# A change to a kernel

A Trainium2 kernel in raw Bass. Each change is traced through the code before it is run; then its result is given, and at the end why.

## The inputs

From the reference program:

~~~python
D_MODEL = 1024
BATCH = 1
SEQ = 256
DEPTH = 1
MOBA_HEADS = 8
HEAD_DIM = 64
MOBA_WIDTH = MOBA_HEADS * HEAD_DIM
MOBA_BLOCK = 256
MOBA_TOPK = 3
MOBA_Q_CHUNK = 32
ROPE_THETA = 500000.0
ROPE_DIM = HEAD_DIM // 4
RWKV_HEADS = 8
RWKV_WIDTH = RWKV_HEADS * HEAD_DIM
RWKV_DECAY_LORA = 64
RWKV_AAA_LORA = 64
RWKV_GATE_LORA = 128
RWKV_SHIFT_WIDTH = 3 * RWKV_WIDTH + RWKV_DECAY_LORA + RWKV_AAA_LORA + RWKV_GATE_LORA
GN_EPS = 64e-5
IN_SIZES = (MOBA_WIDTH, MOBA_WIDTH, MOBA_WIDTH, RWKV_SHIFT_WIDTH, 2 * D_MODEL)
IN_WIDTH = sum(IN_SIZES)
PEER_HEADS = 8
PEER_NKEYS = 128
PEER_EXPERTS = PEER_NKEYS * PEER_NKEYS
PEER_QDIM = 256
PEER_HALF = PEER_QDIM // 2
PEER_TOPK = 16
PEER_CHUNK = 128
RMS_EPS = 1e-6
NEG_INF = -1e30
NSA_HEADS = 8
NSA_KV_HEADS = 2
NSA_GROUP = NSA_HEADS // NSA_KV_HEADS
NSA_HEAD_DIM = 128
CMP_BLOCK = 32
CMP_STRIDE = 16
CMP_HIDDEN = 256
SEL_BLOCK = 64
SEL_TOPK = 16
WINDOW = 512
NSA_Q_BLOCK = 64
MLA_HEADS = 8
MLA_Q_RANK = 384
MLA_KV_RANK = 256
def setup_inputs(seed=0):
    out = dict(first_inputs(seed))
    for name, value in second_inputs(seed + 1).items():
        if name != "x":
            out[name + "_2"] = value
    return out
def setup_inputs(seed=0):
    import zlib
    import numpy as np
    out = dict(_drawn_inputs(seed))
    spreads = {}
    factors = {'b_ada': 3.548,
     'norm1_g': 5.045,
     'q_norm_g': 8.0,
     'k_norm_g': 8.0,
     'rwkv_w2': 6.459,
     'rwkv_k_k': 32.446,
     'rwkv_k_a': 4.026,
     'rwkv_ln_g': 22.42,
     'rwkv_ln_b': 58.282,
     'norm2_g': 3.846,
     'b_ada_2': 3.708,
     'attn_norm_2': 8.0,
     'ffn_norm_2': 14.9,
     'nsa_q_norm_2': 8.0,
     'nsa_kc_norm_2': 91.175,
     'nsa_ks_norm_2': 8.0,
     'nsa_kw_norm_2': 8.0,
     'cmp_k_pe_2': 5.174,
     'mla_cq_norm_2': 8.0,
     'mla_ckv_norm_2': 8.0,
     'mla_q_norm_2': 8.0,
     'mla_k_norm_2': 8.0,
     'b_conv_2': 33.562,
     'cmp_v_pe_2': 6.534}
    for name, (base, spread) in spreads.items():
        noise = np.random.default_rng([zlib.crc32(name.encode()), seed]).standard_normal(out[name].shape)
        drawn = base * np.exp(spread * noise) if base else spread * noise
        out[name] = __import__('jax').numpy.asarray(drawn.astype(out[name].dtype))
    for name, factor in factors.items():
        out[name] = (out[name] * factor).astype(out[name].dtype)
    return out
~~~

## The kernel

This version passes the check below. Parts that the changes do not touch are left out, as marked.

~~~python
from contextlib import ExitStack
import numpy as np
import concourse.bass as bass
from concourse import mybir
F32 = mybir.dt.float32
F32R = mybir.dt.float32r
BF16 = mybir.dt.bfloat16
I32 = mybir.dt.int32
U32 = mybir.dt.uint32
ALU = mybir.AluOpType
ACT = mybir.ActivationFunctionType
AX = mybir.AxisListType.X
P = 128
S = 256
D = 1024
KT = D // P
# ... lines 17 to 25 left out
NK = 128
# ... lines 27 to 37 left out
FIRST = {}
_n = 0
for _name, _count in PHASES:
    FIRST[_name] = _n
    _n += _count
TILES = _n
COUNT = dict(PHASES)
WIDTH = {"uq": 768, "uk": 512, "uv": 512}
COUNT.update(uk=4, uq=6, uv=4)
# ... lines 47 to 51 left out
RING0 = {}
_n = 0
for _name in RINGED:
    RING0[_name] = _n
    _n += COUNT[_name]
SLOTS = 6
BANKS = 3
HSLOTS = 3
SPLIT = ["w_in", "gates1", "wq", "peer", "w_in2", "w_o", "ffn"]
EARLY = 40
# ... lines 62 to 85 left out
KEEP_AT = {n: 128 * i for i, (n, _) in enumerate(KEEP)}
# ... lines 87 to 101 left out
def shape_constants():
    p, f = np.arange(128)[:, None], np.arange(128)[None, :]
    same = (p // 64) == (f // 64)
    keep = [np.eye(128), np.ones((128, 128)), same]
# ... lines 106 to 110 left out
    def rotation(width, half):
        r = np.zeros((128, 128))
        for base in range(0, 128, width):
            for i in range(half):
                r[base + half + i, base + i] = -1.0
                r[base + i, base + half + i] = 1.0
# ... lines 117 to 123 left out
    both = lambda m: np.tile(m[:64, :64], (2, 1))
    one = [*(both(m) for m in (strict, incl, strict, incl)), *(both(m) for m in level), both(level[0].T), both(np.eye(128)), causal, rotation(MD, MD // 8),
           sum_pair, give_pair]
    def table(width):
        half = width // 2
        inv = (np.float32(10000.0) ** (-np.arange(half, dtype=np.float32) * np.float32(2.0) / np.float32(width)))
        ang = np.arange(S, dtype=np.float32)[None, :] * inv.astype(np.float32)[:, None]
        ang = np.tile(ang, (128 // half, 1))
        return [np.cos(ang), np.where(p % width < half, 1.0, -1.0) * np.sin(ang)]
# ... lines 133 to 147 left out
AFTER_WHI = S * NK + 2 * KT * S + HSLOTS * D
# ... lines 149 to 155 left out
def build_layer_pair(nc, a):
    with ExitStack() as ctx:
# ... lines 158 to 180 left out
        sb("arena_middle", [P, S * NK - RAW_AT - 2 * KT * RAW])
# ... lines 182 to 185 left out
        bank = [ctx.enter_context(nc.psum_tensor(f"bank{i}", [P, 512], F32)) for i in range(8)]
        ident, ones, blk64 = (keep[:, KEEP_AT[n]:KEEP_AT[n] + 128] for n in ("ident", "ones", "blk64"))
# ... lines 188 to 205 left out
        rA.update(region(arena, 27136, [("crow", D), ("aring", ASLOTS * D), ("pos", 256)])[0])
# ... lines 207 to 209 left out
        crow = rA["crow"]
# ... lines 211 to 232 left out
        mix1 = r0["AR"][:, 0:2048].rearrange("p (m t) -> p m t", m=KT)
        mixt = r0["AR"][:, 2048:3072].rearrange("p (b k t) -> p b k t", b=2, k=2)
        rB, _ = region(arena, AFTER_WHI, [("crow", D)])
        rB.update(region(arena, 28160, [("aring", (BSLOTS - 1) * D)])[0])
        aringb = [rB["aring"][:, i * D:(i + 1) * D] for i in range(BSLOTS - 1)] + [r0["spare"]]
        att1, _ = region(arena, 28160, [("sm", 768), ("pe", 1152), ("pt", 768), ("mx", 12), ("sm2", 24)])
        G = arena[:, 0:S * NK].rearrange("p (t j) -> p t j", t=S)
        rG, _ = region(arena, S * NK + 2 * KT * S + D, [("A4", 1024), ("B4", 1024)])
# ... lines 241 to 244 left out
        spill = nc.dram_tensor("h_spill", [EARLY, P, S], F32, kind="Internal").ap()
        rG.update(region(xn_flat, 6 * S, [("half", AHALF)])[0])
# ... lines 247 to 306 left out
        landed = [sem(f"landed{i}") for i in range(SLOTS)]
        tile_done = sem("tile_done")
        ring_free = sem("ring_free")
# ... lines 310 to 313 left out
        vdone = sem("vdone")
        gdone = sem("gdone")
        sq_ready, ss_ready, rt_ready, xn_ready = sem("sq_ready"), sem("ss_ready"), sem("rt_ready"), sem("xn_ready")
        crow_loaded, crow_ready = sem("crow_loaded"), sem("crow_ready")
        half_landed, half_free, half_kept = sem("half_landed"), sem("half_free"), sem("half_kept")
        slot_of = lambda n: n % SLOTS
        count_at = lambda n: 16 * (n // SLOTS + 1)
# ... lines 321 to 332 left out
        def blocks(slot, k, width=128, at=0):
            return wring[:, slot, at + k * width:at + (k + 1) * width]
        def ring_tiles(pe, name, body, after=None):
            first, count, ring0 = FIRST[name], COUNT[name], RING0[name]
            def one(slot, bk, landing, ring_n):
                pe.wait_ge(landed[slot], landing)
                if ring_n is not None:
                    pe.wait_ge(ring_free, ring_n)
                body(slot, bank[bk]).then_inc(tile_done, 1)
            rounds = count // SLOTS if count >= 2 * SLOTS else 0
            n = 0
            if rounds and ring0 < BANKS:
                for u in range(SLOTS):
                    free = ring0 + u - BANKS + 1
                    one(slot_of(first + u), (ring0 + u) % BANKS, count_at(first + u), free if free > 0 else None)
                n, rounds = SLOTS, rounds - 1
            if rounds:
                with pe.Fori(0, rounds) as i:
                    for u in range(SLOTS):
                        t = first + n + u
                        one(slot_of(t), (ring0 + n + u) % BANKS, 16 * i + count_at(t),
                            SLOTS * i + (ring0 + n + u - BANKS + 1))
                n += rounds * SLOTS
            for k in range(n, count):
                one(slot_of(first + k), (ring0 + k) % BANKS, count_at(first + k), ring0 + k - BANKS + 1)
                if after:
                    after(k)
        def ring_tiles_split(pe, name, k0=None, k1=None):
            first, ring0 = FIRST[name], RING0[name]
            k0 = SKIP.get(name, 0) if k0 is None else k0
            k1 = COUNT[name] if k1 is None else k1
            def one(k, i=0):
                n = first + k
                pe.wait_ge(lo_ready, SLOTS * i + nth_split[n])
                pe.wait_ge(ring_free, SLOTS * i + (ring0 + k - BANKS + 1))
                split8(pe, bank[(ring0 + k) % BANKS][:, 0:S], n).then_inc(tile_done, 1)
# ... lines 369 to 375 left out
        def act_hi_of(act, name, k):
            n = FIRST[name] + k
            if k < COUNT[name]:
                act_hi(act, n, count_at(n), n - HSLOTS + 1)
        def lo_phase(eng, name, k0=None, k1=None):
            k0 = SKIP.get(name, 0) if k0 is None else k0
            k1 = COUNT[name] if k1 is None else k1
            first, rounds = FIRST[name], (k1 - k0) // SLOTS
# ... lines 384 to 388 left out
        def matmul8(pe, out, slot, x=None):
            x = xn if x is None else x
            for k in range(KT):
                mm = pe.matmul(out, blocks(slot, k), x[:, k, :], start=(k == 0), stop=(k == KT - 1))
            return mm
        hi_ready, lo_ready = sem("hi_ready"), sem("lo_ready")
        x_hi, x_lo = sem("x_hi"), sem("x_lo")
        split_tiles = [FIRST[name] + k for name in SPLIT for k in range(SPLIT2 if name == "w_in2" else COUNT[name])
                       if k >= SKIP.get(name, 0) or (name == "peer" and k < EARLY_SPLIT and k != EARLY_PLAIN)]
        nth_split = {n: i + 1 for i, n in enumerate(split_tiles)}
        def act_hi(act, n, landing, used):
            act.wait_ge(landed[n % SLOTS], landing)
            if used is not None:
                act.wait_ge(tile_done, used)
# ... lines 403 to 427 left out
        def matmul8_tokens(pe, bk, slot, norm=None, width=128):
            for b in range(TT):
                for k in range(KT):
                    if norm is not None and b == 0:
                        pe.wait_ge(xn_ready, KT * norm + k + 1)
                    mm = pe.matmul(bk[:, b * width:(b + 1) * width], xn[:, k, b * 128:(b + 1) * 128],
                                   blocks(slot, k), start=(k == 0), stop=(k == KT - 1))
            return mm
        def tile_wait(eng, name, k):
            eng.wait_ge(tile_done, (MIX_AT[name, k] if (name, k) in MIX_AT else FIRST[name] + k) + 1)
        def ring_bank(name, k):
            return bank[(RING0[name] + k) % BANKS]
        x_scaled = sem("x_scaled")
        NORM_BANK = 4
        def act_square(act, n, m, sq):
            act.activation(sq[:, m, :], hT[:, m, :], ACT.Square).then_inc(sq_ready, 1)
            if n in (1, 3) and m == 1:
                act_table(act, ACT.Sqrt)
        def pe_warm(pe, b, count):
            for _ in range(count):
# ... lines 448 to 454 stand in the diff
                pool.wait_ge(sq_ready, KT * n + m + 1)
# ... lines 456 to 461 stand in the diff
        def norm_sum(pe, n, m, sq):
            pe.wait_ge(sq_ready, KT * n + m + 1)
            mm = pe.matmul(bank[NORM_BANK][:, 0:S], ones, sq[:, m, :], start=(m == 0), stop=(m == KT - 1))
            if m == KT - 1:
                mm.then_inc(ss_ready, 1)
        tables = sem("tables")
        TABLES = [0]
        def act_table(act, function):
            if TABLES[0]:
# ... lines 471 to 473 left out
        def norm_act(act, n, rt):
            act.wait_ge(ss_ready, n + 1)
            act.activation(rt, bank[NORM_BANK][:, 0:S], ACT.Sqrt, scale=1.0 / D, bias=col("eps")).then_inc(rt_ready, 1)
# ... lines 477 to 507 left out
        def split_pair(pe, outs, n, norm):
            for k in range(KT):
                if k % 2 == 0:
                    pe.wait_ge(x_lo, XLO[norm] + k // 2 + 1)
                for i in range(2):
                    mm = three(pe, outs[i], n + i, k, xhi[:, k, :], xlo[:, k, :], k == 0 and (i == 0 or outs[2]),
                               k == KT - 1, skip_group_check=True)
                    if k == KT - 1:
                        mm.then_inc(tile_done, 1)
        nsq = [sq0, rK["sq"].rearrange("p (m t) -> p m t", m=KT), sq3, rF["sq"].rearrange("p (m t) -> p m t", m=KT)]
# ... lines 518 to 532 left out
        def raw_pair(pe, norm, n, outs):
            for k0, k1 in ((0, KT - 2), (KT - 2, KT)):
                for i in range(2):
# ... lines 536 to 539 left out
                    if k1 == KT:
                        mm.then_inc(tile_done, 1)
                    elif i == 0:
                        for m in range(k1, KT):
                            norm_sum(pe, norm, m, nsq[norm])
# ... lines 545 to 548 left out
        def raw_scale(dve, out, bk, rt, add):
            dve.tensor_tensor(out, bk[:, 0:S], rt, ALU.mult)
            return dve.tensor_copy(add, bk[:, S:S + 1])
# ... lines 552 to 587 left out
        def att_pe(pe, jobs, beside=None, between=None):
            def scores(j):
                n, bk = j["n"], score_bank(j)
                if n >= 2:
                    pe.wait_ge(a_max, n - 1)
                for b, (at, w) in enumerate(spans(j)):
                    for i, (q, k) in enumerate(zip(j["q"], j["k"])):
                        mm = pe.matmul(bk[:, at:at + w], q[:, b * 128:(b + 1) * 128], k[:, 0:w],
                                       start=(i == 0), stop=(i == len(j["q"]) - 1))
                mm.then_inc(a_score, 1)
            def turn(j):
# ... lines 599 to 603 left out
                bk = turn_bank(j)
                if j["kind"] == "causal":
                    for k in range(3):
                        mm = pe.transpose(bk[:, k * 128:(k + 1) * 128], p[:, k * 128:(k + 1) * 128], ident)
                else:
                    for b in range(TT):
                        mm = pe.transpose(bk[0:NCMP, b * 128:(b + 1) * 128], p[:, b * NCMP:(b + 1) * NCMP], ident)
# ... lines 611 to 660 left out
        def att_dve(dve, v, jobs, beside=None, outputs_first=False):
# ... lines 662 to 684 left out
            def output(j):
                if j["last"]:
# ... lines 687 to 689 left out
                    else:
                        if j["late"]:
                            dve.wait_ge(ring_free, RING0["late"] + j["late"])
# ... lines 693 to 707 left out
        all_rows, lo, hi = slice(0, 128), slice(0, 64), slice(64, 128)
# ... lines 709 to 719 left out
        def sp_ada(sp):
# ... lines 721 to 723 left out
            def tile(t):
                sp.dma_start(wring[:, t, :], a["w"][t]).then_inc(landed[t], 16)
            sp.dma_start(crow, a["crow"][0:1, :].to_broadcast([P, D])).then_inc(crow_loaded, 16)
# ... lines 727 to 740 left out
        def sp_w_in(sp):
            def tile(t):
                sp.wait_ge(tile_done, t - SLOTS + 1)
                sp.dma_start(wring[:, t % SLOTS, :], a["w"][t]).then_inc(landed[t % SLOTS], 16)
# ... lines 745 to 760 left out
        def sp_layer1_out(sp):
# ... lines 762 to 768 left out
            for j, n in enumerate(range(FIRST["proj"], FIRST["peer"])):
                sp.wait_ge(tile_done, n - SLOTS + 1)
                sp.dma_start(wring[:, n % SLOTS, :], a["w"][n]).then_inc(landed[n % SLOTS], 16)
# ... lines 772 to 774 left out
        def sp_weights(sp, name, skip=0):
            first, count, w = FIRST[name] + skip, COUNT[name] - skip, WIDTH.get(name, D)
            def one(slot, n, freed, w=w):
                sp.wait_ge(tile_done, freed)
                sp.dma_start(wring[:, slot, 0:w], a["w"][n][:, 0:w]).then_inc(landed[slot], 16)
            if name == "mix":
                for kind, t in MIX:
                    n = MIX_AT[kind, t]
                    one(slot_of(n), n, n - SLOTS + 1, WIDTH.get(kind, D))
                return
            rounds = count // SLOTS if count >= 2 * SLOTS else 0
            if rounds:
                with sp.Fori(0, rounds) as i:
                    for u in range(SLOTS):
                        one(slot_of(first + u), SLOTS * i + (first + u), SLOTS * i + (first + u - SLOTS + 1))
            for k in range(rounds * SLOTS, count):
                one(slot_of(first + k), first + k, first + k - SLOTS + 1)
        def sp_peer(sp):
            def tile(n, i=0):
                sp.wait_ge(tile_done, SLOTS * i + (n - SLOTS + 1))
                sp.dma_start(wring[:, n % SLOTS, :], a["w"][SLOTS * i + n]).then_inc(landed[n % SLOTS], 16)
            def half(u, i):
                sp.wait_ge(half_free, 3 * i + (u + 1))
                sp.dma_start(rG["half"], a["ada2"][3 * i + u]).then_inc(half_landed, 16)
# ... lines 799 to 804 left out
            for j in range(EARLY):
                if j < EARLY - 3:
# ... lines 807 to 809 left out
            for j in range(EARLY - 1):
                if j + 3 < EARLY:
                    back(j + 3)
                tile(v_tile(j) + SLOTS)
                if j + 4 in LONE_HALVES:
                    half(LONE_HALVES.index(j + 4), 0)
            first, end, lone = u_tile(EARLY), PEER_ROUNDS - 1, len(LONE_HALVES)
            half(lone, 0)
            with sp.Fori(0, end) as i:
                for u in range(SLOTS):
                    tile(first + SLOTS + u, i)
                    if u % 2:
                        half(lone + u // 2 + 1, i)
# ... lines 823 to 826 left out
        def act_head(act):
            act.wait_ge(crow_loaded, 16)
            act.activation(crow, crow, ACT.Silu).then_inc(crow_ready, 1)
        def dve_ada(dve, n):
            dve.wait_ge(alanded[n % ASLOTS], ada_count(n))
            src = aring[:, n % ASLOTS, :]
            dve.tensor_tensor_reduce(src, src, crow, 1.0, 0.0, ALU.mult, ALU.add, mod[:, n:n + 1]).then_inc(ada_used, 1)
        def dve_head(dve, v):
# ... lines 835 to 850 left out
            dve.wait_ge(crow_ready, 1)
# ... lines 852 to 878 left out
        def pe_w_in(pe):
            for t in range(4):
                pe.wait_ge(landed[t], 16)
# ... lines 882 to 886 left out
            mm.then_inc(tile_done, 4)
# ... lines 888 to 899 left out
        def act_w_in_tile(act, t):
            act_hi_of(act, "w_in", t + 2)
            tile_wait(act, "w_in", t)
            bk = bank[t % BANKS]
# ... lines 904 to 908 left out
        def act_w_in(act):
            for n in (4, 5):
                act_hi(act, n, 16, None)
            act.wait_ge(tile_done, 4)
# ... lines 913 to 1059 left out
        def pe_gates1(pe, n0, n1):
            for n in range(n0, n1):
                t, k = divmod(n, KT)
                tile, r = FIRST["gates1"] + t, RING0["gates1"] + t
                if k == 0:
                    pe.wait_ge(landed[tile % SLOTS], count_at(tile))
                    pe.wait_ge(ring_free, r - BANKS + 1)
# ... lines 1067 to 1073 left out
                if k == KT - 1:
                    mm.then_inc(tile_done, 1)
        def act_gate_hi(act, t):
            if GATE_SPLIT <= t < COUNT["gates1"]:
                n = FIRST["gates1"] + t
                act_hi(act, n, count_at(n), None)
# ... lines 1080 to 1104 left out
        quarters = lambda bk: bk[:, 0:256].rearrange("p (q f) -> p q f", q=PAIRS)
        def act_rwkv(act):
# ... lines 1107 to 1142 left out
            act.dma_start(rB["crow"], a["crow"][0:1, :].to_broadcast([P, D])).then_inc(crow_loaded, 16)
# ... lines 1144 to 1155 left out
        def dve_rwkv(dve, v):
# ... lines 1157 to 1191 left out
            eight = lambda bk: bk[:, :].rearrange("p (u f) -> p u f", u=8)
# ... lines 1193 to 1282 left out
        def pe_rwkv(pe):
# ... lines 1284 to 1315 left out
            for p in range(UN // 2):
# ... lines 1317 to 1319 left out
                bk, bt = bank[3 + p % 2], bank[5 + p % 2]
                for i in range(2):
                    u = 2 * p + i
                    for k in range(2):
                        at = 256 * i + 128 * k
                        for r in (lo, hi):
                            pe.matmul(bk[r, at:at + 128], BKc[r, k, u, :],
# ... lines 1327 to 1333 left out
            for h in range(2):
                if h:
                    pe.wait_ge(u_masked, UN // 2 - 1)
                bk = bank[(7, 3)[h]]
                for i in range(8):
                    u = 8 * h + i
                    for r in (lo, hi):
                        mm = pe.matmul(bk[r, 64 * i:64 * i + 64], ARc[r, u, 0, :], BKc[r, 0, u, :], start=True, stop=True)
                mm.then_inc(t_x, 1)
            def blocks64(bk, n, left, right):
                for i in range(8):
                    u = 8 * (n % 2) + i
                    for r in (lo, hi):
                        mm = pe.matmul(bk[r, 64 * i:64 * i + 64], left[r, u, :], right[r, u, :], start=True, stop=True)
# ... lines 1348 to 1376 left out
            for c in range(NCH):
# ... lines 1378 to 1380 left out
                quarter = lambda bk, q, r: bk[r, 64 * q:64 * q + 64]
# ... lines 1382 to 1424 left out
                mm = pe.matmul(bank[3 + g][:, :], blk64, yb[:, 512 * g:512 * g + 512], start=True, stop=True)
            mm.then_inc(gn_ss, 1)
            pe.wait_ge(bon_in, 1)
            for g in range(2):
                mm = pe.matmul(bank[5 + g][:, :], blk64, rP["rk"][:, 512 * g:512 * g + 512], start=True, stop=True)
            mm.then_inc(bon_ss, 1)
            pe_gates1(pe, AT_END, AT_END + 3)
            pe.wait_ge(gn_in, 1)
            for g in range(2):
# ... lines 1434 to 1450 stand in the diff
                slot, bk = slot_of(first + m), bank[(ring0 + m) % BANKS]
                if half == 0:
                    pe.wait_ge(landed[slot], count_at(first + m))
                    pe.wait_ge(ring_free, ring0 + m - BANKS + 1)
                for k in range(4):
                    mm = pe.matmul(bk[:, half * S:(half + 1) * S], blocks(slot, 4 * half + k), (om, y4)[half][:, k, :],
                                   start=(k == 0), stop=(k == 3))
                if half:
                    mm.then_inc(tile_done, 1)
            for m in range(BANKS):
                part(m, 0)
            pe.wait_ge(rw_out, 1)
            for m in range(BANKS):
                part(m, 1)
            for m in range(BANKS, KT):
                part(m, 0)
                part(m, 1)
        def dve_proj(dve, v):
            g2v = gates.rearrange("p (k m) t -> p k m t", k=2)
            dve.wait_ge(ring_free, RING0["proj"])
            dve.wait_ge(crow_ready, 2)
            for m in range(KT):
                tile_wait(dve, "proj", m)
                v.then(dve.tensor_tensor(mixt[:, m % 2], ring_bank("proj", m)[:, :].rearrange("p (k t) -> p k t", k=2),
                                         g2v[:, :, m, :], ALU.mult))
                dve.tensor_tensor(mix1[:, m, :], mixt[:, m % 2, 0, :], mixt[:, m % 2, 1, :], ALU.add).then_inc(ring_free, 1)
# ... lines 1477 to 1480 left out
                    dve_gsc(dve, v, 1)
        SCALE_AT = next(j for j in range(KT) if dots_before(j + 1) >= KT)
        SHIFT_AT = next(m for m in range(KT) if dots_before(KT + m + 1) >= 2 * KT)
        RAW1 = KT + 1
        raw_add1 = r0["state"][:, 256:256 + RAW1]
        def dve_late_ada(dve, j):
            for i in range(dots_before(j), dots_before(j + 1)):
                dve.wait_ge(blanded[i % BSLOTS], late_count(i))
                src = aringb[i % BSLOTS]
# ... lines 1490 to 1498 stand in the diff
                act.wait_ge(ring_free, RING0["w_out"] + m + 1)
                if m == SHIFT_AT + 1:
                    raw_shift_upper(act, 3)
                raw_upper(act, 1, m)
                act_square(act, 1, m, nsq[1])
                if m in (5, 6):
                    act_hi(act, w + m - 5, count_at(w + m - 5), None)
        def dve_residual(dve, name, vec, beside=None):
# ... lines 1507 to 1513 left out
            dve.wait_ge(ring_free, RING0[name] + COUNT[name])
# ... lines 1515 to 1521 left out
        def act_subk(act):
            act.wait_ge(ring_free, RING0["w_out"] + KT)
            act.dma_start(rK["subk"], a["subk"]).then_inc(side_loaded, 16)
        def pe_route(pe):
            w, r = FIRST["wq"], RING0["wq"]
            pe.wait_ge(ring_free, r + 1 - BANKS + 1)
            pe.wait_ge(x_lo, XLO[1] + SHIFT_AT + 2)
            raw_pair(pe, 1, w, (bank[r % BANKS], bank[(r + 1) % BANKS]))
            for t in range(2, RAW1):
                pe.wait_ge(lo_ready, nth_split[w + t])
                pe.wait_ge(ring_free, r + t - BANKS + 1)
                raw8(pe, bank[(r + t) % BANKS], w + t).then_inc(tile_done, 1)
# ... lines 1534 to 1536 left out
            pe.wait_ge(ring_free, RING0["wq"] + COUNT["wq"])
# ... lines 1538 to 1548 left out
        def act_route(act):
# ... lines 1550 to 1564 left out
            for t in range(COUNT["wq"]):
                act_hi_of(act, "wq", t + 2)
# ... lines 1567 to 1594 left out
        def pe_early(pe, j, k0=0, k1=KT):
            n = P0 + j
            if k0 == 0:
                pe.wait_ge(landed[n % SLOTS], count_at(n))
                if j >= 3:
                    pe.wait_ge(h_early, j - 2)
            for k in range(k0, k1):
                mm = pe.matmul(bank[j % 3][:, 0:S], blocks(n % SLOTS, k), xn[:, k, :], start=(k == 0), stop=(k == KT - 1))
            if k1 == KT:
                mm.then_inc(tile_done, 1)
        def act_early(act, j):
            act.wait_ge(tile_done, P0 + j + 1)
# ... lines 1607 to 1609 left out
        def act_hi_early(act, j):
            n = P0 + j
            act_hi(act, n, count_at(n), n - HSLOTS + 1)
        def pe_early_split(pe, j):
# ... lines 1614 to 1617 left out
            split8(pe, bank[j % 3][:, 0:S], n).then_inc(tile_done, 1)
# ... lines 1619 to 1712 left out
        def pieces_beside(n):
            first, last = (0, 5) if n == 0 else (n + 4, n + 5)
            return [divmod(i, KT) for i in range(first, min(last, (EARLY - TURN_AFTER) * KT))]
# ... lines 1716 to 1736 left out
        def act_gates(act):
# ... lines 1738 to 1740 left out
            for n in range(GROUPS):
# ... lines 1742 to 1749 left out
                if n == GROUPS - 3:
                    act_hi(act, v_tile(0), count_at(v_tile(0)), None)
        P0 = FIRST["peer"]
        ge_slot = lambda e: (e + 2) % 3
        u_tile = lambda j: P0 + (j if j < EARLY else 2 * j - 1)
        v_tile = lambda j: P0 + (EARLY + j if j < EARLY - 1 else 2 * j + 2 if j < NK - 1 else 2 * NK - 1)
        PEER_ROUNDS = (NK - 1 - EARLY) // 3
        LONE_HALVES = (7, 11, 15, 18, 22, 25, 29, 32, 36)
        assert 3 * PEER_ROUNDS == NK - 1 - EARLY == 2 * 6 * KT - len(LONE_HALVES)
# ... lines 1759 to 1780 left out
        def pe_peer(pe):
            def up(j, n, split, free):
                if free is not None:
                    pe.wait_ge(h_summed, free)
                wide8(pe, bank[j % 3][:, :], n, split).then_inc(tile_done, 1)
            def down(j, n, split, weighed, first=False, last=False):
                pe.wait_ge(lo_ready, split)
                pe.wait_ge(w_ready, weighed)
                down_tokens(pe, n, j % 3, first, last).then_inc(tile_done, 1)
            def turn(j, i=0, free=True):
                n, m = u_tile(j), v_tile(j - 1)
                up(j, n, 6 * i + nth_split[n], 3 * i + (j - EARLY - 2) if free else None)
# ... lines 1793 to 1795 left out
            for j in range(EARLY - 1):
                down(j, v_tile(j), nth_split[v_tile(j)], j + 1, first=(j == 0))
            for j in range(EARLY, EARLY + 3):
                turn(j, free=False)
            with pe.Fori(0, PEER_ROUNDS - 1) as i:
                for j in range(EARLY + 3, EARLY + 6):
                    turn(j, i)
            turn(NK - 1)
            n = v_tile(NK - 1)
            down(NK - 1, n, nth_split[n], NK, last=True)
# ... lines 1806 to 1808 left out
                    mm = pe.transpose(bank[m // 2][:, (m % 2) * S + b * 128:(m % 2) * S + (b + 1) * 128],
                                      tok[:, b, m * 128:(m + 1) * 128], ident)
                    if b and m % 2:
                        mm.then_inc(tok_pe, 1)
            n = FIRST["w_in2"]
            pe.wait_ge(lo_ready, nth_split[n + 1])
            for k in range(KT):
                pe.wait_ge(x_lo, XLO[2] + k + 1)
                for i in range(2):
# ... lines 1818 to 1823 stand in the diff
                if n < P0 + COUNT["peer"]:
                    act_hi(act, n, 16 * i + count_at(n), 6 * i + (n - HSLOTS + 1) if n >= P0 + HSLOTS else None)
            def weigh(j, i=0):
                act.wait_ge(w_gated, 3 * i + (j + 1))
                if j >= 3:
                    act.wait_ge(tile_done, (6 * i if j >= EARLY else 0) + (v_tile(j - 3) + 1))
                act.copy(Whi[:, j % 3, :], ge[:, j % 3, :]).then_inc(w_hi, 1)
            def turn(j, i=0, free=True):
                n = u_tile(j)
                hi(n + 2, i)
                act.wait_ge(tile_done, 6 * i + (n + 1))
                act.wait_ge(w_ready, 3 * i + (j - 2))
                act.copy(ge[:, j % 3, :], bank[j % 3][:, S:2 * S]).then_inc(h_rest, 1)
                act.wait_ge(h_summed, 3 * i + (j - EARLY + 1))
# ... lines 1838 to 1840 left out
            act.dma_start(rG["crow2"], a["crow"][1:2, :].to_broadcast([P, D])).then_inc(crow_loaded, 16)
            weigh(0)
            act_hi(act, v_tile(1), count_at(v_tile(1)), None)
# ... lines 1844 to 1847 left out
            act.wait_ge(crow_loaded, 48)
            act.activation(rG["crow2"], rG["crow2"], ACT.Silu).then_inc(half_free, 1)
            for j in range(3, EARLY):
                hi(P0 + EARLY + j + 1)
                weigh(j)
            for j in range(EARLY, EARLY + 3):
                turn(j)
            with act.Fori(0, PEER_ROUNDS - 1) as i:
                for j in range(EARLY + 3, EARLY + 6):
                    turn(j, i)
            turn(NK - 1)
            for k in range(2):
                act_hi_of(act, "w_in2", k)
            act.wait_ge(tok_pe, 1)
            for f in range(2):
                ins = act.copy(tok[:, 0, f * 512:(f + 1) * 512], tok_accs[0][f][:, :])
            ins.then_inc(tok_ready, 1)
            act.wait_ge(tile_done, P0 + COUNT["peer"])
            act.copy(tok[:, 1, 512:1024], tok_accs[1][1][:, :]).then_inc(tok_ready, 1)
            act_table(act, ACT.Sqrt)
            for m in range(KT):
                act.wait_ge(acc_read, m + 1)
# ... lines 1870 to 1877 stand in the diff
                    tile_lo(dve, n, 6 * i + nth_split[n])
            def lower(j, i=0):
                b = j % 3
                dve.wait_ge(w_hi, 3 * i + (j + 1))
# ... lines 1882 to 1893 stand in the diff
                lo(n + 3, i)
                lower(j, i)
            def half(u, i, second):
                dve.wait_ge(half_landed, 48 * i + 16 * (u + 1))
                c = rG["crow2"][:, AHALF:] if second else rG["crow2"][:, :AHALF]
                dve.tensor_tensor_reduce(rG["half"], rG["half"], c, 1.0, 0.0, ALU.mult, ALU.add,
                                         part[:, u % 3:u % 3 + 1]).then_inc(half_free, 1)
                dve.wait_ge(half_free, 3 * i + (u + 2))
                dve.tensor_copy(mod2[:, bass.ds(3 * i + u, 1)], part[:, u % 3:u % 3 + 1]).then_inc(half_kept, 1)
            lo(v_tile(0))
            dve.wait_ge(g_copied, GROUPS)
            for j in range(EARLY):
                if j < 3:
                    dve.wait_ge(h_early, EARLY - 3 + j + 1)
# ... lines 1908 to 1910 left out
                if j == EARLY - 1:
                    lo(u_tile(EARLY))
                if j > 0:
                    lo(v_tile(j))
                lower(j)
                if j in LONE_HALVES:
                    half(LONE_HALVES.index(j), 0, False)
            halves, lone = 2 * 6 * KT, len(LONE_HALVES)
            switch = (6 * KT - lone) // 3
# ... lines 1920 to 1927 stand in the diff
            dve_add_bias(dve, v, 6 * KT, 12 * KT)
            v.did(dve.tensor_scalar(modc(8, 0, KT), modc(8, 0, KT), 0.5, None, ALU.mult))
            for n in (2, 3):
                dve_gsc(dve, v, n)
            for k in range(2):
                tile_lo(dve, FIRST["w_in2"] + k, nth_split[FIRST["w_in2"] + k])
            dve.wait_ge(tok_ready, 1)
            dve.wait_ge(tile_done, FIRST["peer"] + COUNT["peer"])
            dve.tensor_copy(tok[:, 1, 0:512], tok_accs[1][0][:, :]).then_inc(tok_ready, 1)
# ... lines 1937 to 1959 left out
        def pe_w_in2(pe):
            first, ring0 = FIRST["w_in2"], RING0["w_in2"]
            for t in range(2, RAW2):
                pe.wait_ge(lo_ready, nth_split[first + t])
                if t >= 2 + BANKS:
                    pe.wait_ge(ring_free, ring0 + t - BANKS + 1)
                raw8(pe, bank[(ring0 + t) % BANKS], first + t).then_inc(tile_done, 1)
            pe.wait_ge(x_lo, XLO[3])
            ring_tiles_split(pe, "w_in2", RAW2, SUMS_AT)
            pe_nsa_sums(pe)
            ring_tiles_split(pe, "w_in2", SUMS_AT, GIVE_AT)
            pe_nsa_give(pe)
            ring_tiles_split(pe, "w_in2", GIVE_AT, RANK_AT)
            pe_rank_sums(pe)
            ring_tiles_split(pe, "w_in2", RANK_AT, SPLIT2)
            pe.wait_ge(xn_ready, 3 * KT)
            for k in range(SPLIT2, COUNT["w_in2"]):
                n, r = first + k, ring0 + k
                pe.wait_ge(landed[n % SLOTS], count_at(n))
                pe.wait_ge(ring_free, r - BANKS + 1)
                matmul8_tokens(pe, bank[r % BANKS], n % SLOTS).then_inc(tile_done, 1)
        SUMS_AT, GIVE_AT, RANK_AT = 14, 16, 25
        raw_bank2 = lambda t: bank[5 + t] if t < 2 else ring_bank("w_in2", t)
        raw_add2 = r2["kb"][:, 256:256 + RAW2]
        def act_w_in2(act):
            def leave(k):
                tile_wait(act, "w_in2", k)
                bk = ring_bank("w_in2", k)
                two = bk[:, 0:S].rearrange("p (b f) -> p b f", b=TT)
# ... lines 1989 to 1991 left out
                elif k < HEADS2:
                    ins = act.copy(F2[:, k, :], bk[:, 0:S])
                elif k < SPLIT2:
                    ins = act.activation(bg[:, k - HEADS2, :], bk[:, 0:S], ACT.Tanh, scale=0.5)
# ... lines 1996 to 2013 left out
            act_hi_of(act, "w_in2", 3)
            for k in range(1, COUNT["w_in2"]):
                if k == 1:
                    act_hi_of(act, "w_in2", 4)
                elif 2 < k < SPLIT2 - 2:
                    act_hi_of(act, "w_in2", k + 2)
                leave(k - 1)
            leave(COUNT["w_in2"] - 1)
# ... lines 2022 to 2034 left out
        def dve_nsa(dve, v):
            f, ring0 = r2["F2"], RING0["w_in2"]
            dve.wait_ge(ring_free, ring0 + 8)
            dve.tensor_tensor(sq14[:, 0:8, :], F2[:, 0:8, :], F2[:, 0:8, :], ALU.mult)
            dve.wait_ge(ring_free, ring0 + 12)
# ... lines 2040 to 2059 left out
            def rank_squares():
                dve.wait_ge(ring_free, ring0 + 21)
                dve.tensor_tensor(csq, F2[:, 16:21, :], F2[:, 16:21, :], ALU.mult).then_inc(head_sq, 1)
            turn(NH, 14, rank_squares)
            def chunks(i, pe_name):
                for g in range(NG):
                    src = F2[:, 12 + 2 * i + g, :]
                    for half in range(CB // CS):
                        part = src[:, half * CS:half * CS + NCMP * CS].rearrange("p (n l) -> p l n", l=CS)
                        ins = dve.tensor_tensor(XP[:, i, half * CS:(half + 1) * CS, g * NCMP:(g + 1) * NCMP], part,
                                                wide(col(pe_name, half * CS, CS), NCMP), ALU.add)
# ... lines 2071 to 2081 left out
            dve.wait_ge(ring_free, ring0 + 22)
# ... lines 2083 to 2097 left out
        def dve_compressed_values(dve, v):
            dve.wait_ge(ring_free, RING0["w_in2"] + COUNT["w_in2"])
# ... lines 2100 to 2114 left out
        def pe_rank_sums(pe):
            pe.wait_ge(n_qn, 6)
            pe.wait_ge(head_sq, 4)
            for k in range(5):
                mm = pe.matmul(bank[4 + k // 3][:, 0:S], ones, csq[:, k, :], start=(k in (0, 3)), stop=(k in (2, 4)))
# ... lines 2120 to 2132 left out
        def pe_compress(pe, i, name, t):
# ... lines 2134 to 2136 left out
            pe.wait_ge(landed[slot_of(n)], count_at(n))
            for k in range(4):
                mm = pe.matmul(bank[6 + i][32 * k:32 * k + 32, 0:256], XP[:, i, 4 * t + k, :],
                               blocks(slot_of(n), k, 256), start=(t == 0), stop=(t == 7))
            mm.then_inc(tile_done, 1)
# ... lines 2142 to 2175 left out
        def act_compress_silu(act, i):
            act_table(act, ACT.Silu)
# ... lines 2178 to 2180 left out
            act.activation(r2["hidT"][:, 0:60], bank[6 + i][:, 0:60], ACT.Silu).then_inc(cm_ts, 1)
# ... lines 2182 to 2205 left out
        def dve_mla(dve, v):
# ... lines 2207 to 2217 left out
            dve.wait_ge(ring_free, RING0["uk"] + 4)
# ... lines 2219 to 2221 left out
            dve.wait_ge(ring_free, RING0["uq"] + 3)
# ... lines 2223 to 2231 left out
            dve.wait_ge(ring_free, RING0["uq"] + 6)
# ... lines 2233 to 2258 left out
            def beside(t):
# ... lines 2260 to 2268 left out
                if t in WO_LOWER:
                    n = FIRST["w_o"] + WO_LOWER.index(t)
# ... lines 2271 to 2276 left out
        def pe_mla(pe):
            pe.wait_ge(c_n, 1)
            def uq(slot, bk):
                for o in range(2):
                    for k in range(3):
                        mm = pe.matmul(bk[:, o * S:(o + 1) * S], blocks(slot, 3 * o + k), F2[:, 16 + k, :],
                                       start=(k == 0), stop=(k == 2))
                return mm
            def uk(slot, bk):
                for o in range(2):
                    for k in range(2):
                        mm = pe.matmul(bk[:, o * S:(o + 1) * S], blocks(slot, 2 * o + k), F2[:, 19 + k, :],
# ... lines 2289 to 2317 left out
            def up(name, t):
                n, r = MIX_AT[name, t], RING0[name] + t
                pe.wait_ge(landed[slot_of(n)], count_at(n))
                pe.wait_ge(ring_free, r - BANKS + 1)
                dict(uk=uk, uq=uq, uv=uv)[name](slot_of(n), bank[r % BANKS]).then_inc(tile_done, 1)
# ... lines 2323 to 2345 left out
            pe.wait_ge(ring_free, RING0["uv"] + COUNT["uv"])
# ... lines 2347 to 2359 left out
        def pe_late(pe, n0, n1):
            for n in range(n0, n1):
                t, k = divmod(n, KT)
                slot, tile = slot_of(FIRST["late"] + t), FIRST["late"] + t
                if k == 0:
                    pe.wait_ge(landed[slot], count_at(tile))
                    if t == 0:
                        pe.wait_ge(l_q, 3)
                    else:
                        pe.wait_ge(ring_free, RING0["late"] + t)
                mm = pe.matmul(bank[5][:, 0:S], blocks(slot, k), xn[:, k, :], start=(k == 0), stop=(k == KT - 1))
                if k == KT - 1:
                    mm.then_inc(tile_done, 1)
# ... lines 2373 to 2376 left out
        def act_mla(act):
# ... lines 2378 to 2414 left out
            def beside(t):
                act_late(act, t)
                if t in WO_UPPER:
                    n = FIRST["w_o"] + WO_UPPER.index(t)
                    act_hi(act, n, count_at(n), None)
# ... lines 2420 to 2429 left out
        def pe_w_o(pe):
            first, ring0 = FIRST["w_o"], RING0["w_o"]
            for t in range(KT):
                n = first + t
                pe.wait_ge(lo_ready, nth_split[n])
                pe.wait_ge(ring_free, ring0 + t - BANKS + 1)
                for k in range(KT):
                    if t == 0:
                        pe.wait_ge(mix_lo, k + 1)
                    mm = three(pe, bank[(ring0 + t) % BANKS][:, 0:S], n, k, xhi[:, k, :], xlo[:, k, :], k == 0, k == KT - 1)
                mm.then_inc(tile_done, 1)
            norm_summed(pe, 3)
        def act_w_o(act):
            for m in range(KT):
                act.wait_ge(ring_free, RING0["w_o"] + m + 1)
                n = FIRST["w_o"] + HSLOTS + m
                if m < KT - 1:
                    act_hi(act, n, count_at(n), None)
# ... lines 2448 to 2450 left out
                act_square(act, 3, m, nsq[3])
# ... lines 2452 to 2456 left out
        F0 = FIRST["ffn"]
# ... lines 2458 to 2464 left out
        def pe_ffn(pe):
            def up(f, i):
                if f >= 2:
                    pe.wait_ge(f_scaled, 4 * i + 2 * (f - 1))
                for k in range(2):
                    n = up_tile(f) + k
                    pe.wait_ge(lo_ready, 6 * i + nth_split[n])
                    raw8(pe, up_banks(f)[k], n).then_inc(tile_done, 1)
            def down(f, i, first=False, last=False):
# ... lines 2474 to 2477 left out
                if not last:
                    mm.then_inc(tile_done, 1)
            pe.wait_ge(ring_free, RING0["w_o"] + KT - 2)
            raw_pair(pe, 3, F0, up_banks(0))
            pe.wait_ge(ring_free, RING0["w_o"] + KT)
# ... lines 2483 to 2495 left out
        def act_ffn(act):
            def hi(n, i):
                if n < TILES:
                    act_hi(act, n, 16 * i + count_at(n), 6 * i + (n - HSLOTS + 1))
# ... lines 2500 to 2513 left out
            def upper(f, i):
                act.wait_ge(f_w, 4 * i + multiplied(f))
                if f >= 2:
                    act.wait_ge(tile_done, 6 * i + (down_tile(f - 2) + 1))
                act.copy(Whi[:, f % 2, :], Wf[:, f % 2, :]).then_inc(f_upper, 1)
            def silu(f, i):
                act.wait_ge(f_u, 4 * i + convolved(f))
                act.activation(sgf[:, f % 2, :], uf[:, f % 2, 1, :], ACT.Silu).then_inc(f_g, 1)
# ... lines 2522 to 2547 left out
        def dve_ffn(dve, v):
            v.then(dve.memset(zf[:, :, :, 0:2], 0.0))
            def lo(n, i):
                if n < TILES:
                    tile_lo(dve, n, 6 * i + nth_split[n])
            def scale(f, i):
                b = f % 2
                for k in range(2):
                    dve.wait_ge(tile_done, 6 * i + (up_tile(f) + k + 1))
# ... lines 2557 to 2619 left out
        def _(sp):
            sp_ada(sp)
            sp_w_in(sp)
            for name, _ in PHASES[1:]:
                if name == "peer":
                    sp_peer(sp)
                elif name == "proj":
                    sp_layer1_out(sp)
                elif name not in ("w_out", "wq"):
# ... lines 2629 to 2674 left out
        def _(dve):
# ... lines 2676 to 2680 left out
            def beside(m):
# ... lines 2682 to 2689 left out
                if m == KT - 2:
                    tile_lo(dve, FIRST["wq"], nth_split[FIRST["wq"]])
                    raw_rest(dve, 1, m)
                if m == KT - 1:
                    tile_lo(dve, FIRST["wq"] + 1, nth_split[FIRST["wq"] + 1])
            dve_residual(dve, "w_out", 2, beside=beside)
# ... lines 2696 to 2698 left out
            def lo(t):
                n = FIRST["wq"] + t
                tile_lo(dve, n, nth_split[n])
# ... lines 2702 to 2724 left out
            def w_in2_start(dve):
                def lo(t):
                    n = FIRST["w_in2"] + t
                    tile_lo(dve, n, nth_split[n])
                def scale(t):
                    tile_wait(dve, "w_in2", t)
# ... lines 2731 to 2750 left out
            def beside_w_o(m):
                n = FIRST["w_o"] + HSLOTS + m
# ... lines 2753 to 2759 left out
            raw_rest(dve, 3, KT - 1)
            norm_root(dve, v, 3, rtn[3])
            dve_ffn(dve, v)
        @block.gpsimd
        def _(pool):
            pool_moba(pool)
            pool_rwkv(pool)
            att_pool(pool, moba_jobs)
            for n in range(FIRST["gates1"] + GATE_SPLIT, FIRST["gates1"] + COUNT["gates1"]):
# ... lines 2769 to 2774 stand in the diff
            pool_squares(pool, 3)
def column_tiles(w):
    k, n = w.shape
    return w.reshape(k // 128, 128, n // 128, 128).transpose(2, 1, 0, 3).reshape(n // 128, 128, k)
def pack_weights(x):
    w = np.zeros((TILES, 128, D), np.float32)
    def put(name, tiles):
        for t, tile in enumerate(tiles):
            n = MIX_AT[name, t] if (name, t) in MIX_AT else FIRST[name] + t
# ... lines 2784 to 2787 left out
    put("proj", np.concatenate([column_tiles(x["w_proj_moba"][0]), column_tiles(x["w_proj_rwkv"][0])], 2))
    put("w_out", column_tiles(x["w_out"][0]))
    put("wq", column_tiles(x["peer_wq"][0]))
    u = x["peer_u"][0].reshape(NK, NK, KT, 128).transpose(1, 3, 2, 0).reshape(NK, 128, D)
    v = x["peer_v"][0].reshape(NK, NK, D).transpose(1, 0, 2)
    p0 = FIRST["peer"]
    e = EARLY
    w[p0:p0 + e] = np.concatenate([u[3:e], u[:3]])
    w[p0 + e:p0 + 2 * e - 1] = v[:e - 1]
    w[p0 + 2 * e - 1:p0 + 2 * NK - 1:2] = u[e:]
    w[p0 + 2 * e:p0 + 2 * NK - 1:2] = v[e - 1:-1]
    w[p0 + 2 * NK - 1] = v[-1]
# ... lines 2800 to 2805 left out
    put("w_in2", np.concatenate([first2[5:COUNT["w_in2"]], first2[:5]]))
    put("late", first2[COUNT["w_in2"]:])
# ... lines 2808 to 2840 left out
def lay_out(x):
# ... lines 2842 to 2848 left out
    return {
# ... lines 2850 to 2852 left out
        "crow": np.concatenate([x["c"].reshape(1, D), x["c_2"].reshape(1, D)]),
        "subk": np.ascontiguousarray(x["peer_subkeys"][0].transpose(3, 0, 1, 2).reshape(128, 2 * PH * NK)),
# ... lines 2855 to 2868 left out
~~~

## The check

Each version is built for the chip and then run in the instruction-level simulator with its race detector on. The run must end, and the outputs must be finite and agree with the reference within bounds. A version can fail by a data race, a semaphore race, a deadlock, NaN or inf, wrong values, a read of memory that it has not written, or a refusal by the build. The simulator fills memory that was never written with NaN and refuses most reads of bytes that still belong to an earlier tile.

## Change 1, to the kernel above

~~~diff
--- before.py
+++ after.py
@@ -448,7 +448,8 @@
                 pe.matmul(bank[b][:, 0:128], ident, ident, start=True, stop=True)
         sq_summed = sem("sq_summed")
         SUMMED = KT - 2
-        SUMMED_AT = {1: SUMMED - 1, 3: 2 * (SUMMED - 1)}
+        DUOS = SUMMED // 2
+        SUMMED_AT = {1: SUMMED - 1, 3: 2 * (SUMMED - 1) + DUOS}
         def pool_squares(pool, n):
             sq, before = nsq[n], SUMMED_AT[n] - (SUMMED - 1)
             for m in range(1, SUMMED):
@@ -456,6 +457,14 @@
                 if m > 1:
                     pool.wait_ge(sq_summed, before + m - 1)
                 pool.tensor_tensor(sq[:, 0, :], sq[:, 0, :], sq[:, m, :], ALU.add).then_inc(sq_summed, 1)
+        def pool_pairs(pool):
+            for i in range(DUOS):
+                pool.wait_ge(sq_ready, KT * 2 + 2 * i + 2)
+                pool.tensor_tensor(nsq[2][:, 2 * i, :], nsq[2][:, 2 * i, :], nsq[2][:, 2 * i + 1, :],
+                                   ALU.add).then_inc(sq_summed, 1)
+        def pair_sum(pe, i):
+            pe.wait_ge(sq_summed, SUMMED_AT[1] + i + 1)
+            pe.matmul(bank[NORM_BANK][:, 0:S], ones, nsq[2][:, 2 * i, :], start=(i == 0), stop=False)
         def norm_summed(pe, n):
             pe.wait_ge(sq_summed, SUMMED_AT[n])
             pe.matmul(bank[NORM_BANK][:, 0:S], ones, nsq[n][:, 0, :], start=True, stop=False)
@@ -1434,17 +1443,19 @@
                 mm = pe.matmul(bank[3 + g][:, :], blk64, rP["ysq"][:, 512 * g:512 * g + 512], start=True, stop=True)
             mm.then_inc(gn_ss, 1)
             pe_gates1(pe, AT_END + 3, 128)
+        CROW_AT = 13
         def act_rwkv_out(act):
             act.wait_ge(gn_ss, 2)
             for g in range(2):
                 ins = act.activation(rP["rt"][:, 512 * g:512 * g + 512], bank[3 + g][:, :], ACT.Sqrt, scale=1.0 / RN,
                                      bias=col("gn_eps"))
             ins.then_inc(gn_rt, 1)
-            act.wait_ge(crow_loaded, 32)
-            act.activation(rB["crow"], rB["crow"], ACT.Silu).then_inc(crow_ready, 1)
             for t in range(11, COUNT["gates1"]):
                 act_gates1(act, t, t + 1)
                 act_gate_hi(act, t + HSLOTS)
+                if t == CROW_AT:
+                    act.wait_ge(crow_loaded, 32)
+                    act.activation(rB["crow"], rB["crow"], ACT.Silu).then_inc(crow_ready, 1)
         def pe_proj(pe):
             y4, first, ring0 = four(yb), FIRST["proj"], RING0["proj"]
             def part(m, half):
@@ -1490,9 +1501,17 @@
                 dve.tensor_tensor_reduce(src, src, rB["crow"], 1.0, 0.0, ALU.mult, ALU.add,
                                          mod[:, late_row(i):late_row(i) + 1]).then_inc(ada_used, 1)
         def pe_w_out(pe):
-            pe.wait_ge(ring_free, RING0["w_out"])
-            ring_tiles(pe, "w_out", lambda slot, bk: matmul8(pe, bk[:, 0:S], slot, mix1),
-                       after=lambda k: k == KT - 1 and norm_summed(pe, 1))
+            first, ring0, mixed = FIRST["w_out"], RING0["w_out"], RING0["proj"]
+            for t in range(KT):
+                slot, bk = slot_of(first + t), bank[(ring0 + t) % BANKS]
+                pe.wait_ge(landed[slot], count_at(first + t))
+                pe.wait_ge(ring_free, ring0 + t - BANKS + 1)
+                for k in range(KT):
+                    if t == 0 and k >= KT - BANKS + 1:
+                        pe.wait_ge(ring_free, mixed + k + 1)
+                    mm = pe.matmul(bk[:, 0:S], blocks(slot, k), mix1[:, k, :], start=(k == 0), stop=(k == KT - 1))
+                mm.then_inc(tile_done, 1)
+            norm_summed(pe, 1)
         def act_w_out(act):
             w = FIRST["wq"]
             for m in range(KT):
@@ -1818,6 +1837,10 @@
                     mm = raw_three(pe, bank[5 + i], n + i, k)
                     if k == KT - 1:
                         mm.then_inc(tile_done, 1)
+                if k in (3, 5):
+                    pair_sum(pe, (k - 3) // 2)
+            pair_sum(pe, DUOS - 1)
+            for k in range(SUMMED, KT):
                 norm_sum(pe, 2, k, nsq[2])
         def act_peer(act):
             def hi(n, i=0):
@@ -1870,8 +1893,9 @@
                 if m == 0:
                     raw_shift_upper(act, 6)
                 raw_upper(act, 2, m)
+                if m == KT - 1:
+                    act_hi_of(act, "w_in2", 2)
                 act_square(act, 2, m, nsq[2])
-            act_hi_of(act, "w_in2", 2)
         def dve_peer(dve, v):
             def lo(n, i=0):
                 if n < P0 + COUNT["peer"]:
@@ -1882,12 +1906,9 @@
                 dve.tensor_tensor(Wlo[:, b, :], ge[:, b, :], Whi[:, b, :].bitcast(F32), ALU.subtract).then_inc(w_ready, 1)
             def turn(j, i=0):
                 n, b = u_tile(j), j % 3
-                if j < NK - 1:
-                    lo(n + 2, i)
+                lo(n + 2, i)
                 dve.wait_ge(h_rest, 3 * i + (j - EARLY + 1))
                 dve.tensor_tensor(ge[:, b, :], bank[j % 3][:, 0:S], ge[:, b, :], ALU.add).then_inc(h_summed, 1)
-                if j == NK - 1:
-                    lo(n + 2, i)
                 dve.wait_ge(gelu_ready, 3 * i + (j - EARLY + 1))
                 g = G[:, :, 3 * i + j] if j < NK - 1 else G[:, :, j]
                 dve.tensor_tensor(ge[:, b, :], ge[:, b, :], g, ALU.mult).then_inc(w_gated, 1)
@@ -1920,8 +1941,8 @@
             for start, end in ((0, switch), (switch, PEER_ROUNDS)):
                 with dve.Fori(start, end) as i:
                     for j in range(EARLY, EARLY + 3):
+                        half(lone + j - EARLY, i, start > 0)
                         turn(j, i)
-                        half(lone + j - EARLY, i, start > 0)
             turn(NK - 1)
             dve.wait_ge(half_kept, halves)
             v.then(dve.tensor_tensor(mod[:, 6 * KT:], mod2[:, 0:6 * KT], mod2[:, 6 * KT:], ALU.add))
@@ -2769,6 +2790,7 @@
                 tile_lo(pool, n, nth_split[n])
             pool_squares(pool, 1)
             pool_route(pool)
+            pool_pairs(pool)
             pool.wait_ge(lo_ready, nth_split[FIRST["w_in2"] + RAW2 + 2])
             lo_phase(pool, "w_in2", RAW2 + 3, SPLIT2)
             att_pool(pool, nsa_jobs + mla_jobs)
~~~

### Trace

1. Hunks in order.
   - `SUMMED_AT[3]` gains `DUOS`. New `pool_pairs` and `pair_sum` touch `nsq[2]`, `sq_ready`, `sq_summed` and bank 4.
   - `act_rwkv_out`: the crow Silu moves to after t == 13 (`crow_loaded`, `crow_ready`).
   - `pe_w_out`: the single `ring_free` wait becomes finer waits around reads of `mix1`.
   - The norm 2 sums in `pe_peer` become three pair sums plus two single ones.
   - `act_peer`: `act_hi_of("w_in2", 2)` moves ahead of the last square.
   - `dve_peer.turn`: `lo(n + 2)` comes first for j = 127 too.
   - The peer loop: `half` moves before `turn`.
   - The Pool body: `pool_pairs` follows `pool_route`.

2. Counts of `sq_summed`. KT = 8, so SUMMED = 6, DUOS = 3 and `SUMMED_AT = {1: 5, 3: 13}`. `pool_squares(1)` raises it 1..5, `pool_pairs` 6..8. In `pool_squares(3)`, `before` = 13 - 5 = 8: m = 1 gives 9, m = 2 waits for 8 + 1 = 9, and m = 5 gives 13. `norm_summed(3)` waits for 13. `pair_sum(i)` waits for 5 + i + 1 = 6, 7, 8. All printed increments come from the Pool queue, in program order.

3. Can one pair's increment arrive for another pair? The three Pool adds have only `sq_ready` waits between them. The Trainium skill's GPSIMD page says each core goes to instruction N+1 only after its share of N, and that completion needs all eight cores, so increment 7 cannot precede 6. The page's warning about stale reads across cores does not bite: pairs touch rows (0,1), (2,3), (4,5), disjoint, in the same partitions.

4. Inputs of the pairs. `pool.wait_ge(sq_ready, KT * 2 + 2 * i + 2)` gives 18, 20, 22. `act_square(2, m)` raises it to 16 + m + 1, so 18 covers m = 0 and 1, and 22 covers 4 and 5. The add is SBUF to SBUF on Pool, in place on one shape, like the add in `pool_squares`. No PSUM operand reaches Pool.

5. Sums on PE. After k = 3, `(3-3)//2` = 0 runs with start=True; after k = 5, index 1; after the loop, index 2; then `norm_sum` for 6 and 7, with stop and `ss_ready` at m = 7. Rows 0..7 are each counted once. The target is bank 4, while the `raw_three` groups go to banks 5 and 6, so the start flag clears no other group's bits.

6. Who could overwrite `nsq[2]` early? A consumer that follows `ss_ready` also follows the PE reads, each of which follows the Pool add that read the odd row. The order carries through. Where `sq3` lies is left out, but the new accesses stay in the rows that the squares already wrote.

7. Could Pool's new wait starve anything? What followed `pool_route` was a wait for `lo_ready` of tile RAW2 + 2 of `w_in2`, beyond this `split_pair`-like start. ACT's squares need `acc_read` and the raw copies; no printed line makes them wait for Pool there. PE's `x_lo` waits do not depend on the pair sums in any printed line. The inside of `pool_route` is left out, but it stays ahead.

8. Crow Silu. `pe_gates1` runs to n = 128, sixteen tiles of eight, so t goes 11..15 and meets 13. `crow_ready` 2 is awaited in `dve_proj` after `dve.wait_ge(ring_free, RING0["proj"])`, which needs the gate tiles anyway. `act_gates1(11..13)` needs PE and no crow product in the printed lines. The DMA into `rB["crow"]` was issued by ACT earlier, and the buffer is outside the three hi slots since it starts at `AFTER_WHI`. No cycle.

9. `pe_w_out`, t = 0. It waits `ring0 - BANKS + 1` = ring0 - 2. If `w_out` directly follows `proj` in the ring (RINGED is left out; the old wait used `RING0["w_out"]` as the end of proj), this is mixed + 6. `dve_proj` raises `ring_free` on the very add that writes `mix1[:, m, :]`, so mixed + 6 covers rows 0..5. The extra wait starts at k = 8 - 3 + 1 = 6 and asks mixed + 7, then mixed + 8: rows 6 and 7. Every read is covered.

10. Is the bank free? Tile t = 0 reuses the bank of proj tile 5. Its reader is the multiply before the add, tied by `v.then`, and the add for m = 5 gives mixed + 6. DVE may still read proj 6 and 7, in the other two banks of the ring. After t = 0 all proj has drained; t = 3 waits ring0 + 1, w_out tile 0's release. `landed`, `count_at`, `tile_done` and `norm_summed(1)` match the old ring helper, whose rounds are 0 for eight tiles.

11. `act_hi_of("w_in2", 2)` earlier: with F = FIRST["w_in2"], `used` = F + 2 - 3 + 1 = F, all peer tiles done, which ACT has already awaited through `P0 + COUNT["peer"]`. The landing needs SP's `tile_done` F - 3. Neither depends on square 7. The order of hi parts 0, 1, 2, 3 is unchanged.

12. `turn(127)` on DVE: n = P0 + 253 and lo is of P0 + 255. ACT's `turn(127)` runs `hi(n + 2)` first, needing `tile_done` P0 + 253, so tile 252 = v(125). That down needs `lower(125)`, done two turns earlier. A possible cycle through `h_summed` 127 is absent: nothing in this hi waits for it. `tile_lo`'s body is left out.

13. `half` before `turn`, first trips. SP's `half(9)` waits `half_free` 10: crow2 plus nine lone halves, all in the early part. `half(10)` follows tile first + 7, which waits `tile_done` first + 2, so P0 + 79 = u(40) and P0 + 80 = v(39). Their lo parts and `lower(39)` precede turn 40, so DVE's `half(10)` before turn 41 is reachable. `half(11)` needs v(40) = P0 + 82: lo of 81 and 82 and `lower(40)` are in turn 40, reached before turn 42.

14. Middle and end. In general the half before turn j needs v(j-2); PE needs up(j-1) first, whose lo is made in turn j-2 and whose `h_summed` demand is older. For j = 43, u = 5 waits first + 6, so v(41). The last two halves are loaded by left-out lines; a tail in the same pattern asks v(123) and v(124), both behind finished turns. Indices and `half_landed` values are unchanged: 9 + 87 = 96 halves.

15. Weighing: no counter, row or bank comes out unmatched. The riskiest new access is `mix1[:, 6:8, :]` under the early `w_out` start, closed by `pe.wait_ge(ring_free, mixed + k + 1)`; next is the half order, closed by step 13. The remaining doubt is in the left-out SP tail and ring order. A pass is to be expected.

Verdict before the run: it passes the check (chance of passing: 88 in 100).

### Result

The version passed the check. It also gave the right result on a Trainium2 chip.

## Why change 1 passed

A near version failed with a data race:

~~~text
PsumBankConflict: PSUM bank conflict (core 0): PE WRITE(bank2) and the earlier DVE READ(bank2) both use PSUM bank 2, partitions 0-31, and nothing orders them: the earlier instruction is DVE instruction #332 and engine PE is only synchronized with DVE instructions through #329.
Prior Instruction I-11078 : DVE TensorTensor wait:S[tile_done]>=48 out=[dt.float32@arena_set+14336:[[41920, 128], [1, 512]]] in=[dt.float32@bank2_set:[[512, 128], [1, 512]], dt.float32@arena_set+4864:[[41920, 128], [2048, 2], [1, 256]]] op=AluOpType.mult  update:S[vdone]++1
[cut]
~~~

From that version to this one:

~~~diff
--- before.py
+++ after.py
@@ -1506,8 +1506,7 @@
                 slot, bk = slot_of(first + t), bank[(ring0 + t) % BANKS]
                 pe.wait_ge(landed[slot], count_at(first + t))
-                if t:
-                    pe.wait_ge(ring_free, ring0 + t - BANKS + 1)
+                pe.wait_ge(ring_free, ring0 + t - BANKS + 1)
                 for k in range(KT):
-                    if t == 0:
+                    if t == 0 and k >= KT - BANKS + 1:
                         pe.wait_ge(ring_free, mixed + k + 1)
                     mm = pe.matmul(bk[:, 0:S], blocks(slot, k), mix1[:, k, :], start=(k == 0), stop=(k == KT - 1))
~~~

The change lets `pe_w_out` start before all of `proj` has drained, so its first `w_out` tile could overwrite a PSUM bank that DVE is still reading. With BANKS = 3 and `w_out` following `proj` in the ring, tile 0 reuses the bank of `proj` tile 5.

That bank's reader is the ALU.mult in `dve_proj`. The add after it, which writes `mix1[:, 5, :]`, raises `ring_free` to mixed + 6. For t = 0, `pe.wait_ge(ring_free, ring0 + t - BANKS + 1)` asks for exactly mixed + 6. It also covers rows 0 to 5 of `mix1`. Rows 6 and 7 wait for mixed + 7 and mixed + 8.

The near version skipped that wait at t = 0 and asked only for mixed + 1 at k = 0. The matmul of k = 0 could then write bank2 while DVE #332, an ALU.mult waiting for tile_done >= 48, was still reading it. This is likely `proj` tile 5. PE had been ordered only up to mixed + 5 by `pe_proj`'s own wait for tile 7, short of the add of tile 5.

The deciding rule is a skill page's: two engines may not touch one PSUM bank × quadrant at once. The message reports the same conflict.

The trace in hindsight. The forecast rested on a sound cause. Steps 9 and 10 decided it: the t = 0 wait is ring0 - 2 = mixed + 6, which frees the bank of `proj` tile 5 and covers rows 0 to 5, and the k >= 6 waits cover the rest. Step 9 assumed that `w_out` directly follows `proj`, as RINGED is left out; the bank2 message agrees with that. Steps 6, 7, 12 and 14 leaned on lines left out, and the pass settles them for this build in the simulator; the chip run gave the right result.

To carry over. When one wait for a whole stage is split into per-row waits, check separately that the first write into a reused PSUM bank still waits for that bank's last reader, since waits for the input rows do not imply it.
